# A change to a kernel

A Trainium2 kernel in Tile. Each change is traced through the code before it is run; then its result is given, and at the end why.

## The inputs

From the reference program:

~~~python
D_MODEL = 2048
BATCH = 1
SEQ = 256
DEPTH = 1
GRID_W = 64
CTX_LEN = 256
EPS = 1e-6
MLA_HEADS = 8
MLA_NOPE = 128
MLA_ROPE = 64
MLA_V = 128
MLA_Q_RANK = 512
MLA_KV_RANK = 512
MLA_SCALE = (MLA_NOPE + MLA_ROPE) ** -0.5
ROPE_BASE = 10000.0
NA_HEADS = 4
NA_HEAD_DIM = 128
NA_KH = 8
NA_KW = 16
NA_SCALE = NA_HEAD_DIM ** -0.5
FN_GROUPS = 4
FN_CH = 128
MLA_WIDTH = MLA_HEADS * MLA_V
NA_WIDTH = NA_HEADS * NA_HEAD_DIM
FN_WIDTH = FN_GROUPS * FN_CH
MIX_WIDTH = MLA_WIDTH + NA_WIDTH + FN_WIDTH
IN_SPLITS = (MLA_Q_RANK, MLA_KV_RANK, MLA_ROPE, NA_WIDTH, NA_WIDTH, NA_WIDTH, FN_WIDTH)
IN_COLS = sum(IN_SPLITS)
D_FF = 5632
CONV_W = 3
Q_BLOCK = 128
HEAD_DIM = 64
A_Q_HEADS = 16
A_KV_HEADS = 4
A_GROUP = A_Q_HEADS // A_KV_HEADS
WINDOW = 128
B_HEADS = 16
BLOCK = 128
D_FF_2 = ((8 * D_MODEL // 3 + 255) // 256) * 256
A_Q_W = A_Q_HEADS * HEAD_DIM
A_KV_W = A_KV_HEADS * HEAD_DIM
B_W = B_HEADS * HEAD_DIM
IN_WIDTH = sum(IN_SPLITS_2)
_drawn_inputs = setup_inputs
def setup_inputs(seed=0):
    out = dict(first_inputs(seed))
    for name, value in second_inputs(seed + 1).items():
        if name != "x":
            out[name + "_2"] = value
    return out
def setup_inputs(seed=0):
    import zlib
    import numpy as np
    out = dict(_drawn_inputs(seed))
    spreads = {}
    factors = {'g_attn': 7.577,
     'g_ffn': 3.292,
     'g_q': 8.0,
     'g_kv': 8.0,
     'na_rpb': 8.0,
     'conv_b': 4.058,
     'norm_mix_g_2': 5.144,
     'sink_logits_2': 17.777,
     'norm_ffn_g_2': 4.065,
     'norm_final_g_2': 7.653}
    for name, (base, spread) in spreads.items():
        noise = np.random.default_rng([zlib.crc32(name.encode()), seed]).standard_normal(out[name].shape)
        drawn = base * np.exp(spread * noise) if base else spread * noise
        out[name] = __import__('jax').numpy.asarray(drawn.astype(out[name].dtype))
    for name, factor in factors.items():
        out[name] = (out[name] * factor).astype(out[name].dtype)
    return out
~~~

## The kernel

This version passes the check below. Parts that the changes do not touch are left out, as marked.

~~~python
import numpy as np
import concourse.bass as bass
import concourse.tile as tile
from concourse import mybir
F32 = mybir.dt.float32
F32R = mybir.dt.float32r
AF = mybir.ActivationFunctionType
ALU = mybir.AluOpType
AX = mybir.AxisListType
PSUM = bass.MemoryType.PSUM
P = 128
T = 256
D = 2048
KD = D // P
# ... lines 15 to 26 left out
C_D3, C_M01, C_MNEG, C_TRI, C_NEG1 = 2242, 2626, 2754, 2882, 3010
C_END = 3138
V_B = 0
V_GATTN, V_GFFN, V_GFIN, V_NMIX, V_NFFN, V_NFIN = 96, 112, 128, 144, 160, 176
V_GQ, V_GKV = 192, 196
# ... lines 32 to 54 stand in the diff
            self.u_dma < self.nraw or self.free[self.u_dma - self.nraw]
        ):
            tag, ap, n, cuts = self.units[self.u_dma]
            t = self.rawp.tile([P, 2048], F32, tag="raw", name=f"raw{self.u_dma}")
# ... lines 59 to 142 stand in the diff
    def d1(q):
        for ct in range(16):
# ... lines 145 to 150 stand in the diff
            f1(i)
    for tag, n in (("qa", 8), ("ka", 2), ("va", 2), ("qb", 8), ("kb", 8), ("vb", 8), ("ga", 16)):
        for i in range(n):
            add(tag, a["w" + tag][i], H2)
    for i in range(16):
        add("gb", a["wgb"][i], H2)
        add("ya", a["wya"][i], H2)
# ... lines 158 to 172 left out
def emit(tc, nc, a, dump=lambda name, t: None):
    V, S, PE = nc.vector, nc.scalar, nc.tensor
    open_pools = []
    def pool(name, bufs=1, side="left", space=None):
        kw = dict(name=name, bufs=bufs, reuse_waits="tile")
        if space is not None:
            kw["space"] = space
        else:
            kw["side"] = side
        cm = tc.tile_pool(**kw)
        p = cm.__enter__()
        open_pools.append(cm)
        p_cm[id(p)] = cm
        return p
    p_cm = {}
    def close(p):
        cm = p_cm.pop(id(p))
        open_pools.remove(cm)
        cm.__exit__(None, None, None)
    def mm(out, l, r, start, stop, **kw):
        PE.matmul(out, l, r, start=start, stop=stop, **kw)
    def mm3(out, wh, wl, xh, xl, first, last, **kw):
        PE.matmul(out, wh, xh, start=first, stop=False, **kw)
        PE.matmul(out, wh, xl, start=False, stop=False, **kw)
        PE.matmul(out, wl, xh, start=False, stop=last, **kw)
    cpool = pool("const")
# ... lines 199 to 205 stand in the diff
            try:
                next(bgq[0])
                n -= 1
            except StopIteration:
                bgq.pop(0)
# ... lines 211 to 223 stand in the diff
    nc.gpsimd.dma_start(cst, a["cst"][:, 0:C_PERS])
    ident = cst[:, C_ID:C_ID + 128]
    ones = cst[:, C_ONE:C_ONE + 128]
    sel = cst[:, C_SEL:C_SEL + 2]
    vec = cpool.tile([P, V_END], F32, name="vec")
    nc.gpsimd.dma_start(vec, a["vec"])
    sinks = cpool.tile([P, 16], F32, name="sinks")
    nc.gpsimd.dma_start(sinks, a["sinks"].partition_broadcast(P))
    modc = cpool.tile([P, 64], F32, name="modc")
    small = pool("small", 4)
    keep = pool("keep")
    K8 = keep.tile([P, 8, T], F32R, name="K8")
    def rsqrt_tok(acc, ntt, psp, pstag, name):
        pm = psp.tile([P, 512], F32, tag=pstag, name=f"pm_{name}")
        for t in range(ntt):
            mm(pm[:, t:t + 1], acc[:, t * P:(t + 1) * P], ones[:, 0:1], True, True)
        return pm
    def rsqrt_of(src, n, inv_dim, y):
        m = small.tile([P, 4], F32, tag="rs_m", name="rs_m")
        s = small.tile([P, 4], F32, tag="rs_s", name="rs_s")
        t = small.tile([P, 4], F32, tag="rs_t", name="rs_t")
        m, s, t = m[:, :n], s[:, :n], t[:, :n]
        V.tensor_scalar(m, src, inv_dim, EPS, op0=ALU.mult, op1=ALU.add)
        S.activation(s, m, AF.Sqrt)
        V.reciprocal(y, s)
        V.tensor_tensor(t, y, y, ALU.mult)
        V.tensor_tensor(t, t, m, ALU.mult)
        V.tensor_scalar(t, t, -0.5, 1.5, op0=ALU.mult, op1=ALU.add)
        V.tensor_tensor(y, y, t, ALU.mult)
    def bcast_tok(y, ntt, psp, pstag, name):
        pb = psp.tile([P, 512], F32, tag=pstag, name=f"pb_{name}")
        for t in range(ntt):
            dg = small.tile([P, P], F32, tag="rs_d", name="rs_d", bufs=2)
# ... lines 257 to 269 stand in the diff
    Hh = hp.tile([P, KD, 512], F32R, name="Hh")
    Hl = hp.tile([P, KD, 512], F32R, name="Hl")
    xp = pool("xp", side="right")
    xc = xp.tile([P, KD, 512], F32, name="xc")
    s1 = pool("s1", 2, side="right")
    cvt = s1.tile([P, KD, 2], F32, name="cvt", bufs=1)
    nc.gpsimd.dma_start(cvt, a["cvt"])
    s32 = s1.tile([P, KD, 32], F32, name="s32", bufs=1)
    V.memset(s32, 0.0)
    for q in range(4):
        nc.sync.dma_start(xc[:, 4 * q:4 * q + 4], a["xc"][q])
# ... lines 281 to 292 stand in the diff
            S.activation(accx, xc[:, 0], AF.Square)
        else:
            sq = s1.tile([P, 512], F32, tag="h", name="sq")
            S.activation(sq, xc[:, k], AF.Square)
            V.tensor_tensor(accx, accx, sq, ALU.add)
    yx = small.tile([P, 4], F32, name="yx", bufs=1)
    pm = rsqrt_tok(accx, 4, psS, "s", "x")
    rsqrt_of(pm[:, 0:4], 4, 1.0 / D, yx)
    rxb = s1.tile([P, 512], F32, name="rxb", bufs=1)
# ... lines 302 to 329 stand in the diff
        mm(sps[:, 0:2], gsb[:, 0:128], sel, True, True)
        mm(sps[:, 2:4], gsb[:, 128:256], sel, True, True)
        ab = s1.tile([P, 4], F32, tag="ab", name="ab")
        V.tensor_scalar(ab[:, 0:2], sps[:, 0:2], b1[:, kt:kt + 1], vec[:, V_GATTN + kt:V_GATTN + kt + 1],
                        op0=ALU.add, op1=ALU.mult)
        V.tensor_scalar(ab[:, 2:4], sps[:, 2:4], vec[:, V_B + kt:V_B + kt + 1], None, op0=ALU.add)
        t = s1.tile([P, 512], F32, tag="h", name="xr")
# ... lines 337 to 347 left out
    kr = s2a.tile([P, 512], F32, name="kr")
    qn = s2a.tile([P, 4, T], F32, name="qn")
    kn = s2a.tile([P, 4, 512], F32, name="kn")
    vn = s2a.tile([P, 4, 512], F32, name="vn")
    rqb = s2a.tile([P, T], F32, name="rqb")
    rkb = s2a.tile([P, 512], F32, name="rkb")
    rkt = s2a.tile([P, 8], F32, name="rkt")
    s2f = pool("s2f", side="right")
    fT = s2f.tile([P, 4, T], F32, name="fT")
    rope = s2f.tile([P, 640], F32, name="rope")
# ... lines 358 to 391 stand in the diff
            mm(pm[:, 2 + t:3 + t], acck[:, t * P:(t + 1) * P], ones[:, 0:1], True, True)
# ... lines 393 to 400 stand in the diff
        k = 0
        for c in cuts:
            hi, lo = ws.take(tag)
            base = k
            while k < c:
                j = k - base
                h, l = (xh[k], xl[k]) if isinstance(xh, list) else (xh[:, k, 0:n1], xl[:, k, 0:n1])
                mm3(ps, hi[:, j * P:(j + 1) * P], lo[:, j * P:(j + 1) * P], h, l, k == 0, k == nk - 1)
                k += 1
    def gbank(name):
        return psg.tile([P, 512], F32, tag="g", name=name)
    ps = gbank("ps_kr")
    unit_T(ps, "kr", Hh, Hl, n1=512)
    S.copy(kr, ps)
    bg()
    for i in range(4):
# ... lines 417 to 423 stand in the diff
    for i in range(4):
# ... lines 425 to 441 stand in the diff
            for kk in range(2):
                k = 4 * i + 2 * c + kk
                for t in range(4):
# ... lines 445 to 452 stand in the diff
        else:
            V.tensor_copy(vn[:, t], pv[t])
    bg_all()
    dump("kr", kr)
    dump("fT", fT)
    dump("qn", qn)
    dump("kn", kn)
    dump("vn", vn)
    dump("rkt", rkt)
    close(s2w)
    close(hp)
    s3o = pool("s3o")
    qno = s3o.tile([P, 8, T], F32, name="qno")
    qro = s3o.tile([P, 4, T], F32, name="qro")
# ... lines 467 to 483 stand in the diff
    fp = pool("fp", 2)
    dft = fp.tile([P, 1280], F32, name="dft", bufs=1)
    nc.gpsimd.dma_start(dft, a["cst"][:, C_DFC:C_DFC + 1280])
    wfn = fp.tile([P, 4, P], F32, name="wfn", bufs=1)
# ... lines 488 to 491 left out
    def rotate(src, dst, psp, tag):
        pr = psp.tile([P, 512], F32, tag=tag, name="pr")
        mm(pr[:, 0:T], rotm, src, True, True)
        t1 = fp.tile([P, T], F32, tag="rt", name="rt")
        V.tensor_tensor(t1, pr[:, 0:T], sinb, ALU.mult)
        V.tensor_tensor(dst, src, cosb, ALU.mult)
        V.tensor_tensor(dst, dst, t1, ALU.add)
# ... lines 499 to 505 stand in the diff
            S.copy(sA, pa)
# ... lines 507 to 513 stand in the diff
            sB = fp.tile([P, T], F32, tag="fb", name="fb")
# ... lines 515 to 531 stand in the diff
        return ps.rearrange("p (a t) -> p a t", a=2)
    for u in range(3):
        ws_u = []
# ... lines 535 to 559 stand in the diff
            ps = gbank("ps_uk")
            for k in range(4):
                hi, lo = ws_u[k // 2]
# ... lines 563 to 571 stand in the diff
            ps = gbank("ps_uv")
            for k in range(4):
                hi, lo = ws_u[k // 2]
                o = (k % 2) * 512
# ... lines 576 to 584 stand in the diff
    dump("kno", kno)
# ... lines 586 to 601 stand in the diff
    mna = s4.tile([P, 64], F32, name="mna", bufs=1)
    nc.gpsimd.dma_start(mna, a["cst"][:, C_NA:C_NA + 64])
    for q in range(2):
        V.tensor_tensor(bm[:, q].rearrange("p h (r c) -> p (h r) c", c=64),
                        bm[:, q].rearrange("p h (r c) -> p (h r) c", c=64),
# ... lines 607 to 613 stand in the diff
            mx = small.tile([P, 1], F32, tag="mx", name="mx")
            V.reduce_max(mx, ps, axis=AX.X)
            nm = small.tile([P, 1], F32, tag="nm", name="nm")
            V.tensor_scalar(nm, mx, -scale, None, op0=ALU.mult)
            pr = s4.tile([P, 512], F32, tag="p", name="p")
            sm = small.tile([P, 1], F32, tag="sm", name="sm")
# ... lines 620 to 629 stand in the diff
                st["pt"] = s4.tile([P, 4, T], F32, tag="pt", name="pt", bufs=2)
            S.copy(st["pt"][:, :, qb * P:(qb + 1) * P], pt)
        def f2():
            if qb == 0:
                return
            o = pso.tile([P, 512], F32, tag="o", name="ps_o")
            for k in range(4):
# ... lines 637 to 642 stand in the diff
        for qb in range(2):
            def score(ps, h=h, qb=qb):
                mm(ps, qn[:, h, qb * P:(qb + 1) * P], kn[:, h], True, True)
            tasks.append(softmax_task(score, bm[:, qb, h], 1.0, vn, h, 8 + h, qb, st))
    for h in range(8):
        st = {}
        for qb in range(2):
            def score(ps, h=h, qb=qb):
                o = 64 * (h % 2)
# ... lines 652 to 672 stand in the diff
        nc.gpsimd.dma_start(X[:, 4 * q:4 * q + 4], a["xc"][q][:, :, 0:T])
    acc1 = xres.tile([P, T], F32, name="acc1")
    acc2 = xres.tile([P, T], F32, name="acc2")
    rb = xres.tile([P, T], F32, name="rb")
    rtok = xres.tile([P, 8], F32, name="rtok")
    gt1 = xres.tile([P, 16], F32, name="gt1")
# ... lines 679 to 682 left out
    def accum_sq(acc, src, first, wp, scale=None):
        if first:
            S.activation(acc, src, AF.Square, **({} if scale is None else {"scale": scale}))
        else:
            sq = wp.tile([P, T], F32, tag="sq", name="sq5")
            S.activation(sq, src, AF.Square, **({} if scale is None else {"scale": scale}))
            V.tensor_tensor(acc, acc, sq, ALU.add)
    for ct in range(16):
# ... lines 691 to 698 stand in the diff
            accum_sq(acc1, X[:, c], c == 0, w5)
    dump("X1", X)
    A2 = xres.tile([P, 16], F32, name="A2")
    B2 = xres.tile([P, 16], F32, name="B2")
    gt2 = xres.tile([P, 16], F32, name="gt2")
# ... lines 704 to 719 stand in the diff
    ap_ = pool("actp", 2, side="right")
    w6 = pool("w6", 2, side="right")
    for k in range(KD):
        t = w6.tile([P, T], F32, tag="ht", name="ht")
        V.scalar_tensor_tensor(t, X[:, k], A2[:, k:k + 1], rb, op0=ALU.mult, op1=ALU.mult)
        S.activation(Hh[:, k], t, AF.Identity, bias=B2[:, k:k + 1])
# ... lines 726 to 736 left out
        ps = psg.tile([P, 2, T], F32, tag="g", name="ps_up")
# ... lines 738 to 763 left out
    V.tensor_tensor(gg, vec[:, V_GFIN:V_GFIN + 16], vec[:, V_NMIX:V_NMIX + 16], ALU.mult)
    def finish1(ct):
        accum_sq(acc1, X[:, ct], ct == 0, w6)
        accum_sq(acc2, X[:, ct], ct == 0, w6, scale=vec[:, V_GFIN + ct:V_GFIN + ct + 1])
        g = gg[:, ct:ct + 1]
        S.activation(Hh[:, ct], X[:, ct], AF.Identity, scale=g)
# ... lines 770 to 775 stand in the diff
            ffn1_pair(p)
# ... lines 777 to 796 stand in the diff
    vb_ = bq.tile([P, 2, 1024], F32, name="vb")
    oap = pool("oap", side="right")
# ... lines 799 to 805 stand in the diff
    mneg = cb[:, 512:640]
    tri = cb[:, 640:768]
    neg1 = cb[:, 768:896]
    gap = c8.tile([P, 16, T], F32, name="ga")
# ... lines 810 to 817 stand in the diff
            if ct % 4 == 3:
                yield
    def proj_T(tag, n, dst, scale=None):
        for i in range(n):
# ... lines 822 to 827 stand in the diff
                else:
                    V.scalar_tensor_tensor(dst[:, i - 1:i + 1], gate2(ps), scale, bc2(rb), op0=ALU.mult, op1=ALU.mult)
            bg(1)
# ... lines 831 to 840 stand in the diff
                for kk in range(nk // 2):
                    k = nk * i + (nk // 2) * c + kk
# ... lines 843 to 853 stand in the diff
        o = 64 * half
# ... lines 855 to 861 stand in the diff
            s = w8.tile([P, 384], F32, tag="e0", name="sw")
            V.scalar_tensor_tensor(s, d3, slope, ps[:, 0:384], op0=ALU.mult, op1=ALU.add)
# ... lines 864 to 874 left out
            V.tensor_scalar(s[:, 0:128], s[:, 0:128], sm[:, 0:1], None, op0=ALU.mult)
# ... lines 876 to 882 stand in the diff
            S.copy(t, pt[:, 0:384])
            st["t", half] = t
        def f2():
            if half == 0:
                st["o"] = pso.tile([P, 512], F32, tag="o", name="ps_wo")
            t = st["t", half]
# ... lines 889 to 893 left out
            if half:
                split_out(st["o"][:, 0:T], oah[:, j], oal[:, j])
# ... lines 896 to 898 left out
    def stick_task(j, half, st):
# ... lines 900 to 906 stand in the diff
            e = w8.tile([P, 384], F32, tag="e0", name="ez")
            S.activation(e, z[:, 0:384], AF.Abs)
            S.activation(e, e, AF.Exp, scale=-1.0)
            S.activation(e, e, AF.Ln, bias=1.0)
            V.scalar_tensor_tensor(e, z[:, 0:384], 0.0, e, op0=ALU.max, op1=ALU.add)
            V.tensor_tensor(diag(e), diag(e), bc2(m01), ALU.mult)
# ... lines 913 to 923 left out
        def f2():
            if half == 0:
                st["o"] = pso.tile([P, 512], F32, tag="o", name="ps_so")
# ... lines 927 to 969 left out
    for i in range(16):
# ... lines 971 to 975 left out
        py = psg.tile([P, 2, T], F32, tag="g", name="ps_y")
        for b, (xh, xl) in enumerate(((oah, oal), (obh, obl))):
            hi, lo = ws.take("ya")
# ... lines 979 to 984 left out
    dump("merged", gap)
    close(obp)
    close(oap)
    close(bq)
    for k in range(KD):
        S.copy(Hh[:, k], gap[:, k])
# ... lines 991 to 1001 stand in the diff
    w9 = pool("w9", 2)
    for ct in range(16):
        if ct % 2 == 0:
            ps = psg.tile([P, 2, T], F32, tag="g", name="ps_out2")
        unit_T(ps[:, ct % 2], "out2", Hh, Hl)
# ... lines 1007 to 1016 left out
    ap_ = pool("actp2", 2, side="right")
    w6 = pool("w62", 2, side="right")
    acts = {}
    def ffn2_pair(p):
        q, j = divmod(p, 11)
        ah, al = act_tiles(q)
        ps = psg.tile([P, 2, T], F32, tag="g", name="ps_fin")
        for i in range(2):
# ... lines 1025 to 1031 stand in the diff
        S.activation(sg, u[:, 0], AF.Silu)
        t = w6.tile([P, T], F32, tag="ht", name="at2")
        V.tensor_tensor(t, sg, u[:, 1], ALU.mult)
        S.copy(ah[:, j], t)
        V.tensor_tensor(al[:, j], t, ah[:, j].bitcast(F32), ALU.subtract)
    def down2(q):
        ah, al = act_tiles(q)
        for ct in range(16):
# ... lines 1040 to 1042 left out
            if ct % 2:
                V.tensor_tensor(X[:, ct - 1:ct + 1], ps, X[:, ct - 1:ct + 1], ALU.add)
                if q == 3:
                    accum_sq(acc1, X[:, ct - 1], ct == 1, w6)
                    accum_sq(acc1, X[:, ct], False, w6)
    for p in range(12):
        ffn2_pair(p)
    for q in range(4):
        down2(q)
        for p in range(11 * (q + 1) + 1, min(11 * (q + 2) + 1, 44)):
# ... lines 1053 to 1064 stand in the diff
def constants():
    f4 = np.float32
    c = np.zeros((P, C_END), f4)
# ... lines 1068 to 1075 left out
    pos = np.arange(T)
# ... lines 1077 to 1087 left out
    st = np.clip(w - 8, 0, 48)
# ... lines 1089 to 1137 left out
    uq = w_uq[0].reshape(512, 8, 192)
    d["wuq"] = wide(np.concatenate([uq[:, :, 0:128].reshape(512, 1024), uq[:, :, 128:192].reshape(512, 512)], axis=1), 512, 4)
    ukv = w_ukv[0].reshape(512, 8, 256)
# ... lines 1141 to 1158 left out
    qa = w2[:, 0:1024].reshape(D, 16, 64)
# ... lines 1160 to 1195 left out
~~~

## The check

Each version is built for the chip and then run in the instruction-level simulator with its race detector on. The run must end, and the outputs must be finite and agree with the reference within bounds. A version can fail by a data race, a semaphore race, a deadlock, NaN or inf, wrong values, a read of memory that it has not written, or a refusal by the build. The simulator fills memory that was never written with NaN and refuses most reads of bytes that still belong to an earlier tile. Tile gives a tile its slot at its first write; tiles of one tag take their slots in the order in which the code first writes them, while other ready work may be reordered; a deadlock over slots is found when the kernel is built.

## Change 1, to the kernel above

~~~diff
--- before.py
+++ after.py
@@ -32,23 +32,26 @@
 V_CB = 200
 V_CW = 288
 V_END = 552
+NMAN = 16
 class Stream:
-    def __init__(self, nc, units, rawp, hip, lop, nraw, la):
+    def __init__(self, nc, units, rawp, hip, lop, nraw, la, auto):
+        self.auto = auto
         self.nc, self.units = nc, units
         self.rawp, self.hip, self.lop = rawp, hip, lop
         self.nraw, self.la = nraw, la
         self.u_dma = 0
         self.free = [False] * len(units)
         self.raw = {}
-        self.subs = []
-        self.rawseq = []
+        self.ops = []
+        self.subtag = []
         for u, (tag, ap, n, cuts) in enumerate(units):
             if cuts is None:
-                self.rawseq.append(u)
+                self.ops.append((tag, u, 0, n, True))
                 continue
             for i in range(len(cuts) - 1):
-                self.subs.append((u, cuts[i], cuts[i + 1], i == len(cuts) - 2))
-        self.s_split = self.s_take = self.r_take = 0
+                self.ops.append(("split", u, cuts[i], cuts[i + 1], i == len(cuts) - 2))
+                self.subtag.append(tag)
+        self.pos = self.s_split = self.s_take = 0
         self.ready = {}
     def pump_dma(self):
         while self.u_dma < len(self.units) and (
@@ -59,84 +62,86 @@
             self.nc.sync.dma_start(t[:, :n], ap)
             self.raw[self.u_dma] = t
             self.u_dma += 1
-    def pump_split(self):
+    def release(self, u):
+        self.free[u] = True
+        del self.raw[u]
+        self.pos += 1
         self.pump_dma()
-        while self.s_split < min(self.s_take + self.la, len(self.subs)):
-            u, a, b, last = self.subs[self.s_split]
+    def pump(self):
+        self.pump_dma()
+        while self.pos < len(self.ops):
+            kind, u, a, b, last = self.ops[self.pos]
             if u not in self.raw:
                 break
             raw = self.raw[u]
-            hi = self.hip.tile([P, 1024], F32R, tag="hi", name=f"hi{self.s_split}")
-            lo = self.lop.tile([P, 1024], F32R, tag="lo", name=f"lo{self.s_split}")
-            n = b - a
-            self.nc.scalar.copy(hi[:, :n], raw[:, a:b])
-            self.nc.vector.tensor_tensor(lo[:, :n], raw[:, a:b], hi[:, :n].bitcast(F32), ALU.subtract)
-            self.ready[self.s_split] = (hi, lo)
-            self.s_split += 1
-            if last:
-                self.free[u] = True
-                del self.raw[u]
-                self.pump_dma()
+            if kind == "split":
+                if self.s_split >= self.s_take + self.la:
+                    break
+                hi = self.hip.tile([P, 1024], F32R, tag="hi", name=f"hi{self.s_split}")
+                lo = self.lop.tile([P, 1024], F32R, tag="lo", name=f"lo{self.s_split}")
+                n = b - a
+                self.nc.scalar.copy(hi[:, :n], raw[:, a:b])
+                self.nc.vector.tensor_tensor(lo[:, :n], raw[:, a:b], hi[:, :n].bitcast(F32), ALU.subtract)
+                self.ready[self.s_split] = (hi, lo)
+                self.s_split += 1
+                if last:
+                    self.release(u)
+                else:
+                    self.pos += 1
+            elif kind == "auto":
+                self.auto(raw)
+                self.release(u)
+            else:
+                break
     def take(self, tag):
-        self.pump_split()
+        self.pump()
         s = self.s_take
-        assert self.units[self.subs[s][0]][0] == tag, (tag, self.units[self.subs[s][0]][0])
+        assert self.subtag[s] == tag, (tag, self.subtag[s])
         self.s_take += 1
-        self.pump_split()
+        self.pump()
         return self.ready.pop(s)
     def take_raw(self, tag):
-        self.pump_split()
-        u = self.rawseq[self.r_take]
-        assert self.units[u][0] == tag, (tag, self.units[u][0])
+        self.pump()
+        kind, u, a, b, last = self.ops[self.pos]
+        assert kind == tag, (kind, tag)
         return self.raw[u]
     def done_raw(self):
-        u = self.rawseq[self.r_take]
-        self.r_take += 1
-        self.free[u] = True
-        del self.raw[u]
-        self.pump_dma()
+        self.release(self.ops[self.pos][1])
+        self.pump()
 def plan(a):
     units = []
     def add(tag, ap, cuts):
         units.append((tag, ap, cuts[-1] if cuts else ap.shape[-1], cuts))
     H2 = (0, 1024, 2048)
     HQ = (0, 768, 1408)
-    mods = [("mod", a["wmt"][i]) for i in range(64)]
-    def mod(n):
+    mods = [a["wmt"][i] for i in range(64)]
+    def mod(n, tag="auto"):
         for _ in range(n):
-            if mods:
-                units.append((mods[0][0], mods[0][1], 2048, None))
-                mods.pop(0)
+            units.append((tag, mods.pop(0), 2048, None))
     for kt in range(KD):
         add("wma", a["wma"][kt, 0], None)
         add("wma", a["wma"][kt, 1], None)
         if kt % 2 == 0:
             add("win1", a["win1"][kt // 2], H2)
     add("kr", a["wkr"], H2)
-    for i in range(4):
-        add("f", a["wf"][i], H2)
-        mod(1)
-    for i in range(4):
-        add("qn", a["wqn"][i], H2)
-        mod(1)
-    for i in range(4):
-        add("kn", a["wkn"][i], H2)
-        mod(2)
-    for i in range(4):
-        add("vn", a["wvn"][i], H2)
-        mod(2)
+    mod(1)
+    for tag, n, m in (("f", 4, 1), ("qn", 4, 1), ("kn", 4, 4), ("vn", 4, 4)):
+        for i in range(n):
+            add(tag, a["w" + tag][i], H2)
+            if m == 4:
+                mod(2)
+            elif i % 2:
+                mod(1)
     for i in range(3):
         add("uq", a["wuq"][i], H2)
-        mod(1)
     for i in range(4):
         add("ukv", a["wukv"][i], H2)
-        mod(2)
-    for i in range(16):
         mod(1)
+    mod(NMAN, "man")
     for i in range(16):
         add("out", a["wout"][i], H2)
-        mod(1)
-    assert not mods
+        if i % 2 and len(mods) > 16:
+            mod(1)
     def f1(p):
         add("up", a["wup"][2 * p], H2)
         add("up", a["wup"][2 * p + 1], H2)
@@ -145,6 +150,9 @@
             add("down", a["wdown"][q, ct], HQ)
     for i in range(12):
         f1(i)
+        if mods:
+            mod(min(2, len(mods)))
+    assert not mods
     for q in range(4):
         d1(q)
         for i in range(11 * (q + 1) + 1, min(11 * (q + 2) + 1, 44)):
@@ -199,7 +207,7 @@
     wraw = pool("wraw", 4)
     whi = pool("whi", 4)
     wlo = pool("wlo", 4)
-    ws = Stream(nc, plan(a), wraw, whi, wlo, 4, 3)
+    ws = Stream(nc, plan(a), wraw, whi, wlo, 4, 3, lambda raw: mod_mac(raw))
     bgq = []
     def bg(n=1):
         while n > 0 and bgq:
@@ -211,13 +219,12 @@
     def bg_all():
         while bgq:
             bg(1)
-    def pipe(tasks):
+    def pipe(tasks, lag=(0, 2, 3)):
         n = len(tasks)
-        depth = max(len(t) for t in tasks)
-        for tick in range(n + depth - 1):
-            for j in range(depth):
-                t = tick - j
-                if 0 <= t < n and j < len(tasks[t]):
+        for tick in range(n + lag[-1]):
+            for j in range(len(lag)):
+                t = tick - lag[j]
+                if 0 <= t < n:
                     tasks[t][j]()
             yield
     cst = cpool.tile([P, C_PERS], F32, name="cst")
@@ -257,13 +264,14 @@
             V.tensor_scalar(dg, ident, y[:, t:t + 1], None, op0=ALU.mult)
             mm(pb[:, t * P:(t + 1) * P], ones, dg, True, True)
         return pb[:, :ntt * P]
+    nmod = [0]
+    def mod_mac(raw):
+        i = nmod[0]
+        nmod[0] += 1
+        V.tensor_tensor_reduce(raw, raw, sb, 1.0, 0.0, ALU.mult, ALU.add, modc[:, i:i + 1])
     def mod_step():
-        raw = ws.take_raw("mod")
-        i = mod_step.i
-        mod_step.i += 1
-        V.tensor_tensor_reduce(raw, raw, sb, 1.0, 0.0, ALU.mult, ALU.add, modc[:, i:i + 1])
+        mod_mac(ws.take_raw("man"))
         ws.done_raw()
-    mod_step.i = 0
     sbp = pool("sbp", side="right")
     sb = sbp.tile([P, D], F32, name="sb")
     hp = pool("hp")
@@ -281,12 +289,35 @@
     ws.pump_dma()
     S.activation(s32[:, :, 0:2], cvt, AF.Silu)
     nc.gpsimd.dma_start(sb, a["crow"].partition_broadcast(P))
-    S.activation(sb, sb, AF.Silu)
-    psA = pool("psA", space=PSUM)
     psG = pool("psG", space=PSUM)
     psS = pool("psS", space=PSUM)
+    psA = pool("psA", space=PSUM)
     pcq = [psA.tile([P, 2, 256], F32, tag=f"cq{i}", name=f"pcq{i}") for i in range(2)]
     pckv = [psA.tile([P, 512], F32, tag=f"ck{i}", name=f"pck{i}") for i in range(4)]
+    def g1a(k):
+        hi, lo = ws.take("win1")
+        for j in range(4):
+            o = pcq[j // 2][:, j % 2]
+            for n, (l, r) in enumerate(((hi, Hh), (hi, Hl), (lo, Hh))):
+                mm(o, l[:, j * P:(j + 1) * P], r[:, k, 0:T], k == 0 and j % 2 == 0 and n == 0,
+                   k == KD - 1 and n == 2, skip_group_check=True)
+        for j in range(4):
+            mm3(pckv[j], hi[:, 512 + j * P:640 + j * P], lo[:, 512 + j * P:640 + j * P], Hh[:, k], Hl[:, k],
+                k == 0, k == KD - 1)
+    def gemv(kt):
+        gps = psG.tile([P, 256], F32, tag="g", name="gps")
+        for half in range(2):
+            raw = ws.take_raw("wma")
+            for kk8 in range(8):
+                kk = half * 8 + kk8
+                c = kk % 4
+                mm(gps[32 * c:32 * c + 32, :], s32[:, kk, :], raw[:, kk8 * 256:(kk8 + 1) * 256],
+                   kk < 4, kk >= 12, tile_position=(0, 32 * c))
+            ws.done_raw()
+        gsb = s1.tile([P, 256], F32, tag="gsb", name="gsb")
+        V.tensor_copy(gsb, gps)
+        return gsb
+    gsb0 = gemv(0)
     accx = s1.tile([P, 512], F32, name="accx", bufs=1)
     for k in range(KD):
         if k == 0:
@@ -302,28 +333,9 @@
     S.copy(rxb, bcast_tok(yx, 4, psS, "s", "x"))
     b1 = s1.tile([P, 16], F32, name="b1", bufs=1)
     V.tensor_scalar(b1, vec[:, V_B + 16:V_B + 32], 1.0, None, op0=ALU.add)
-    def g1a(k):
-        hi, lo = ws.take("win1")
-        for j in range(4):
-            o = pcq[j // 2][:, j % 2]
-            for n, (l, r) in enumerate(((hi, Hh), (hi, Hl), (lo, Hh))):
-                mm(o, l[:, j * P:(j + 1) * P], r[:, k, 0:T], k == 0 and j % 2 == 0 and n == 0,
-                   k == KD - 1 and n == 2, skip_group_check=True)
-        for j in range(4):
-            mm3(pckv[j], hi[:, 512 + j * P:640 + j * P], lo[:, 512 + j * P:640 + j * P], Hh[:, k], Hl[:, k],
-                k == 0, k == KD - 1)
+    S.activation(sb, sb, AF.Silu)
     for kt in range(KD):
-        gps = psG.tile([P, 256], F32, tag="g", name="gps")
-        for half in range(2):
-            raw = ws.take_raw("wma")
-            for kk8 in range(8):
-                kk = half * 8 + kk8
-                c = kk % 4
-                mm(gps[32 * c:32 * c + 32, :], s32[:, kk, :], raw[:, kk8 * 256:(kk8 + 1) * 256],
-                   kk < 4, kk >= 12, tile_position=(0, 32 * c))
-            ws.done_raw()
-        gsb = s1.tile([P, 256], F32, tag="gsb", name="gsb")
-        V.tensor_copy(gsb, gps)
+        gsb = gemv(kt) if kt else gsb0
         if kt:
             g1a(kt - 1)
         sps = psS.tile([P, 512], F32, tag="s", name="sps")
@@ -358,34 +370,31 @@
     nc.gpsimd.dma_start(rope, a["cst"][:, C_COS:C_COS + 640])
     cosb, sinb, rotm = rope[:, 0:256], rope[:, 256:512], rope[:, 512:640]
     s2b = pool("s2b", side="right")
-    cq = s2b.tile([P, 4, T], F32, name="cq")
-    ckv = s2b.tile([P, 4, 512], F32, name="ckv")
-    s2w = pool("s2w", 2, side="right")
-    for i in range(2):
-        S.copy(cq[:, 2 * i:2 * i + 2], pcq[i])
-    for i in range(4):
-        if i % 2:
-            S.copy(ckv[:, i], pckv[i])
-        else:
-            V.tensor_copy(ckv[:, i], pckv[i])
+    cqh, cql = K8[:, 0:4], K8[:, 4:8]
+    ckh = s2b.tile([P, 4, 512], F32R, name="ckh")
+    ckl = s2b.tile([P, 4, 512], F32R, name="ckl")
+    s2w = pool("s2w", 1, side="right")
+    accq = s2w.tile([P, T], F32, name="accq")
+    acck = s2w.tile([P, 512], F32, name="acck")
+    for k in range(4):
+        for src, h, l, acc, v0, n in ((pcq[k // 2][:, k % 2], cqh, cql, accq, V_GQ, T), (pckv[k], ckh, ckl, acck, V_GKV, 512)):
+            g = vec[:, v0 + k:v0 + k + 1]
+            S.activation(h[:, k], src, AF.Identity, scale=g)
+            V.scalar_tensor_tensor(l[:, k], src, g, h[:, k].bitcast(F32), op0=ALU.mult, op1=ALU.subtract)
+            if k == 0:
+                S.activation(acc, src, AF.Square)
+            else:
+                sq = s2w.tile([P, 512], F32, tag="sq", name="sq2", bufs=2)
+                S.activation(sq[:, :n], src, AF.Square)
+                V.tensor_tensor(acc, acc, sq[:, :n], ALU.add)
+    close(psA)
     close(psS)
     close(psG)
-    close(psA)
     psg = pool("psg", 3, space=PSUM)
-    psa = pool("psa", 1, space=PSUM)
-    dump("cq", cq)
-    dump("ckv", ckv)
+    pss = pool("pss", 3, space=PSUM)
+    pso = pool("pso", 2, space=PSUM)
     def latent_norms():
-        accq = s2w.tile([P, T], F32, name="accq", bufs=1)
-        acck = s2w.tile([P, 512], F32, name="acck", bufs=1)
-        for src, acc, n in ((cq, accq, T), (ckv, acck, 512)):
-            S.activation(acc, src[:, 0], AF.Square)
-            for k in range(1, 4):
-                sq = s2w.tile([P, 512], F32, tag="sq", name="sq2")
-                S.activation(sq[:, :n], src[:, k], AF.Square)
-                V.tensor_tensor(acc, acc, sq[:, :n], ALU.add)
-        yield
-        pm = psa.tile([P, 512], F32, tag="a0", name="pmq")
+        pm = pss.tile([P, 512], F32, tag="s", name="pmq")
         for t in range(2):
             mm(pm[:, t:t + 1], accq[:, t * P:(t + 1) * P], ones[:, 0:1], True, True)
         for t in range(4):
@@ -393,8 +402,8 @@
         rsqrt_of(pm[:, 0:4], 4, 1.0 / 512, rkt[:, 0:4])
         rsqrt_of(pm[:, 4:6], 2, 1.0 / 512, rkt[:, 4:6])
         yield
-        S.copy(rqb, bcast_tok(rkt[:, 0:2], 2, psa, "a1", "q"))
-        S.copy(rkb, bcast_tok(rkt[:, 2:6], 4, psa, "a2", "k"))
+        S.copy(rqb, bcast_tok(rkt[:, 0:2], 2, pss, "s", "q"))
+        S.copy(rkb, bcast_tok(rkt[:, 2:6], 4, pss, "s", "k"))
         yield
     bgq.append(latent_norms())
     def unit_T(ps, tag, xh, xl, nk=16, cuts=(8, 16), n1=T):
@@ -417,7 +426,6 @@
         if i % 2 == 0:
             ps = gbank("ps_f")
         unit_T(ps[:, (i % 2) * T:(i % 2 + 1) * T], "f", Hh, Hl)
-        mod_step()
         bg()
         if i % 2:
             S.copy(fT[:, i - 1:i + 1], ps.rearrange("p (a t) -> p a t", a=2))
@@ -425,17 +433,15 @@
         if i % 2 == 0:
             ps = gbank("ps_qn")
         unit_T(ps[:, (i % 2) * T:(i % 2 + 1) * T], "qn", Hh, Hl)
-        mod_step()
         bg()
         if i % 2:
             S.mul(qn[:, i - 1:i + 1], ps.rearrange("p (a t) -> p a t", a=2), NA_SCALE)
     for i in range(4):
         ps = gbank("ps_kn")
         unit_T(ps, "kn", Hh, Hl, n1=512)
-        mod_step()
-        mod_step()
         S.copy(kn[:, i], ps)
-    pv = [psa.tile([P, 512], F32, tag=f"a{t}", name=f"pv{t}") for t in range(4)]
+    pv = [pss.tile([P, 512], F32, tag="s", name=f"pv{t}") for t in range(3)]
+    pv.append(pso.tile([P, 512], F32, tag="o", name="pv3"))
     for i in range(4):
         for c in range(2):
             hi, lo = ws.take("vn")
@@ -445,8 +451,6 @@
                     for n, (l, r) in enumerate(((Hh, hi), (Hh, lo), (Hl, hi))):
                         mm(pv[t], l[:, k, t * P:(t + 1) * P], r[:, kk * 512:(kk + 1) * 512], k == 0 and n == 0,
                            k == 15 and n == 2)
-        mod_step()
-        mod_step()
     for t in range(4):
         if t % 2:
             S.copy(vn[:, t], pv[t])
@@ -467,17 +471,6 @@
     kno = s3o.tile([P, 8, 512], F32, name="kno")
     kro = s3o.tile([P, 512], F32, name="kro")
     vm = s3o.tile([P, 4, 1024], F32, name="vm")
-    s3l = pool("s3l")
-    cqh = s3l.tile([P, 4, T], F32R, name="cqh")
-    cql = s3l.tile([P, 4, T], F32R, name="cql")
-    ckh = s3l.tile([P, 4, 512], F32R, name="ckh")
-    ckl = s3l.tile([P, 4, 512], F32R, name="ckl")
-    for src, h, l, v0 in ((cq, cqh, cql, V_GQ), (ckv, ckh, ckl, V_GKV)):
-        for k in range(4):
-            g = vec[:, v0 + k:v0 + k + 1]
-            S.activation(h[:, k], src[:, k], AF.Identity, scale=g)
-            V.scalar_tensor_tensor(l[:, k], src[:, k], g, h[:, k].bitcast(F32), op0=ALU.mult, op1=ALU.subtract)
-    close(s2b)
     def split_out(ps_ap, h, l, eng_hi=None):
         S.copy(h, ps_ap)
         V.tensor_tensor(l, ps_ap, h.bitcast(F32), ALU.subtract)
@@ -499,7 +492,7 @@
     def fourier(g):
         st = {}
         def a0():
-            pa = psa.tile([P, 2, 256], F32, tag="a0", name="pfa")
+            pa = pss.tile([P, 2, 256], F32, tag="s", name="pfa")
             for t in range(2):
                 mm(pa[:, t], fT[:, g, t * P:(t + 1) * P], dfc, True, True)
             sA = fp.tile([P, 2, 256], F32, tag="fa", name="fa")
@@ -507,7 +500,7 @@
             st["a"] = sA
         def a1():
             sA = st["a"]
-            pb = psa.tile([P, 512], F32, tag="a1", name="pfb")
+            pb = pss.tile([P, 512], F32, tag="s", name="pfb")
             for t in range(2):
                 mm(pb[:, 0:T], sA[:, t, 0:128], dfl[:, t], t == 0, False)
                 mm(pb[:, 0:T], sA[:, t, 128:256], dsl[:, t], False, t == 1)
@@ -515,17 +508,15 @@
             V.tensor_copy(sB, pb[:, 0:T])
             st["b"] = sB
         def a2():
-            pc = psa.tile([P, 512], F32, tag="a2", name="pfc")
+            pc = pso.tile([P, 512], F32, tag="o", name="pfc")
             mm(pc[:, 0:T], wfn[:, g], st["b"], True, True)
             split_out(pc[:, 0:T], K8[:, g], K8[:, 4 + g])
         return [a0, a1, a2]
     def krope():
-        rotate(kr[:, 0:T], kro[:, 0:T], psa, "a3")
+        rotate(kr[:, 0:T], kro[:, 0:T], pso, "o")
         S.copy(kro[:, T:512], kr[:, T:512])
         yield
-    bgq.append(pipe([fourier(g) for g in range(4)]))
     bgq.append(krope())
-    bg(2)
     def bc2(x, n=2):
         return x.unsqueeze(1).to_broadcast([P, n, x.shape[-1]])
     def gate2(ps):
@@ -535,25 +526,28 @@
         for c in range(2):
             hi, lo = ws.take("uq")
             ws_u.append((hi, lo))
-        pss = [gbank("ps_uq") for _ in range(2)]
+        pu = [gbank("ps_uq") for _ in range(2)]
         for j in range(4):
             for k in range(4):
                 hi, lo = ws_u[k // 2]
                 o = (k % 2) * 512 + j * P
-                mm3(pss[j // 2][:, (j % 2) * T:(j % 2 + 1) * T], hi[:, o:o + P], lo[:, o:o + P], cqh[:, k], cql[:, k],
+                mm3(pu[j // 2][:, (j % 2) * T:(j % 2 + 1) * T], hi[:, o:o + P], lo[:, o:o + P], cqh[:, k], cql[:, k],
                     k == 0, k == 3)
             if j % 2:
                 if u < 2:
                     c0 = 4 * u + j - 1
-                    V.tensor_tensor(qno[:, c0:c0 + 2], gate2(pss[j // 2]), bc2(rqb), ALU.mult)
+                    V.tensor_tensor(qno[:, c0:c0 + 2], gate2(pu[j // 2]), bc2(rqb), ALU.mult)
                 else:
-                    V.tensor_tensor(qro[:, j - 1:j + 1], gate2(pss[j // 2]), bc2(rqb), ALU.mult)
-        mod_step()
+                    V.tensor_tensor(qro[:, j - 1:j + 1], gate2(pu[j // 2]), bc2(rqb), ALU.mult)
         bg(2)
-    for j in range(4):
-        rotate_src = fp.tile([P, T], F32, tag="rsrc", name="rsrc")
-        S.copy(rotate_src, qro[:, j])
-        rotate(rotate_src, qro[:, j], psa, "a4")
+    def qrope():
+        for j in range(4):
+            src = fp.tile([P, T], F32, tag="rsrc", name="rsrc")
+            S.copy(src, qro[:, j])
+            rotate(src, qro[:, j], pso, "o")
+            yield
+    bgq.append(qrope())
+    bgq.append(pipe([fourier(g) for g in range(4)]))
     for u in range(2):
         ws_u = [ws.take("ukv") for c in range(2)]
         for j in range(4):
@@ -563,9 +557,7 @@
                 o = (k % 2) * 512 + j * P
                 mm3(ps, hi[:, o:o + P], lo[:, o:o + P], ckh[:, k], ckl[:, k], k == 0, k == 3)
             V.tensor_tensor(kno[:, 4 * u + j], ps, rkb, ALU.mult)
-        mod_step()
-        mod_step()
-        bg(2)
+            bg()
     for u in range(2):
         ws_u = [ws.take("ukv") for c in range(2)]
         for t in range(4):
@@ -576,9 +568,7 @@
                 mm3(ps, ckh[:, k, t * P:(t + 1) * P], ckl[:, k, t * P:(t + 1) * P], hi[:, o:o + 512], lo[:, o:o + 512],
                     k == 0, k == 3)
             S.activation(vm[:, t, u * 512:(u + 1) * 512], ps, AF.Copy, scale=rkt[:, 2 + t:3 + t])
-        mod_step()
-        mod_step()
-        bg(2)
+            bg()
     bg_all()
     dump("qno", qno)
     dump("qro", qro)
@@ -586,16 +576,12 @@
     dump("kro", kro)
     dump("vm", vm)
     close(fp)
-    close(s3l)
+    close(s2b)
     close(s2f)
     op = pool("op", side="right")
     oh = op.tile([P, 12, T], F32R, name="oh")
     ol = op.tile([P, 12, T], F32R, name="ol")
-    close(psa)
-    close(psg)
-    pss_ = pool("pss", 3, space=PSUM)
-    pst = pool("pst", 3, space=PSUM)
-    pso = pool("pso", 2, space=PSUM)
+    S.preload_act_table_set("natural_log_exp_and_others")
     s4 = pool("s4", 3)
     bm = s4.tile([P, 2, 4, 256], F32, name="bm", bufs=1)
     nc.gpsimd.dma_start(bm, a["nab"])
@@ -607,7 +593,7 @@
                         mna.unsqueeze(1).to_broadcast([P, 16, 64]), ALU.add)
     def softmax_task(score, bias, scale, vsrc, h, ocol, qb, st):
         def f0():
-            ps = pss_.tile([P, 512], F32, tag="s", name="ps_s")
+            ps = pss.tile([P, 512], F32, tag="s", name="ps_s")
             score(ps)
             if bias is not None:
                 V.tensor_tensor(ps[:, 0:256], ps[:, 0:256], bias, ALU.add)
@@ -620,10 +606,10 @@
             S.activation(pr, ps, AF.Exp, bias=nm, scale=scale, accum_out=sm)
             rs = small.tile([P, 1], F32, tag="rsm", name="rsm")
             V.reciprocal(rs, sm)
-            V.tensor_scalar(pr, pr, rs, None, op0=ALU.mult)
+            S.mul(pr, pr, rs)
             st["p", qb] = pr
         def f1():
-            pt = pst.tile([P, 4, P], F32, tag="t", name="ps_t")
+            pt = psg.tile([P, 4, P], F32, tag="g", name="ps_t")
             for k in range(4):
                 PE.transpose(pt[:, k], st["p", qb][:, k * P:(k + 1) * P], ident)
             if qb == 0:
@@ -637,6 +623,7 @@
                 mm(o[:, 0:T], vsrc[:, k, h * P:(h + 1) * P], st["pt"][:, k], k == 0, k == 3)
             split_out(o[:, 0:T], oh[:, ocol], ol[:, ocol])
         return [f0, f1, f2]
+    n_man = nmod[0]
     tasks = []
     for h in range(4):
         st = {}
@@ -652,21 +639,14 @@
                 mm(ps, qno[:, h, qb * P:(qb + 1) * P], kno[:, h], True, False)
                 mm(ps, qro[o:o + 64, h // 2, qb * P:(qb + 1) * P], kro[o:o + 64], False, True)
             tasks.append(softmax_task(score, None, MLA_SCALE, vm, h, h, qb, st))
-    n = 0
-    for _ in pipe(tasks):
-        n += 1
-        if n % 3 != 0 and mod_step.i < 51:
+    for n, _ in enumerate(pipe(tasks)):
+        if n % 3 != 0 and nmod[0] < n_man + NMAN:
             mod_step()
-    while mod_step.i < 51:
+    while nmod[0] < n_man + NMAN:
         mod_step()
     dump("oh", oh.bitcast(F32))
     close(s4)
-    close(pso)
-    close(pst)
-    close(pss_)
     close(s3o)
-    psg = pool("psg5", 5, space=PSUM)
-    psa = pool("psa5", 1, space=PSUM)
     xres = pool("xres")
     X = xres.tile([P, KD, T], F32, name="X")
     for q in range(4):
@@ -691,8 +671,6 @@
         if ct % 2 == 0:
             ps = psg.tile([P, 512], F32, tag="g", name="ps_out")
         unit_T(ps[:, (ct % 2) * T:(ct % 2 + 1) * T], "out", o16[0], o16[1])
-        if mod_step.i < 64:
-            mod_step()
         for c in (ct - 1, ct) if ct % 2 else ():
             V.scalar_tensor_tensor(X[:, c], ps[:, (c % 2) * T:(c % 2 + 1) * T], gt1[:, c:c + 1], X[:, c],
                                    op0=ALU.mult, op1=ALU.add)
@@ -704,16 +682,14 @@
     V.tensor_tensor(A2, modc[:, 16:32], vec[:, V_B + 64:V_B + 80], ALU.add)
     V.scalar_tensor_tensor(A2, A2, 1.0, vec[:, V_GFFN:V_GFFN + 16], op0=ALU.add, op1=ALU.mult)
     V.tensor_tensor(B2, modc[:, 32:48], vec[:, V_B + 48:V_B + 64], ALU.add)
-    V.tensor_tensor(gt2, modc[:, 48:64], vec[:, V_B + 80:V_B + 96], ALU.add)
     close(w5)
     close(op)
     close(s2a)
-    close(sbp)
-    def norm_tok(acc, y, extra=None):
-        pm = rsqrt_tok(acc, 2, psa, "a0", "n")
+    def norm_tok(acc, y):
+        pm = rsqrt_tok(acc, 2, pss, "s", "n")
         rsqrt_of(pm[:, 0:2], 2, 1.0 / D, y)
     norm_tok(acc1, rtok[:, 0:2])
-    S.copy(rb, bcast_tok(rtok[:, 0:2], 2, psa, "a1", "n"))
+    S.copy(rb, bcast_tok(rtok[:, 0:2], 2, pso, "o", "n"))
     hp2 = pool("hp2", side="right")
     Hh = hp2.tile([P, KD, T], F32R, name="Hh2")
     Hl = hp2.tile([P, KD, T], F32R, name="Hl2")
@@ -770,6 +746,7 @@
         V.scalar_tensor_tensor(Hl[:, ct], X[:, ct], g, Hh[:, ct].bitcast(F32), op0=ALU.mult, op1=ALU.subtract)
     for p in range(12):
         ffn1_pair(p)
+    V.tensor_tensor(gt2, modc[:, 48:64], vec[:, V_B + 80:V_B + 96], ALU.add)
     for q in range(4):
         down1(q, finish1 if q == 3 else None)
         for p in range(11 * (q + 1) + 1, min(11 * (q + 2) + 1, 44)):
@@ -777,20 +754,20 @@
     dump("X2", X)
     close(w6)
     close(ap_)
-    norm_tok(acc1, rtok[:, 0:2])
-    pm = rsqrt_tok(acc2, 2, psa, "a0", "n2")
-    V.tensor_tensor(rtok[:, 6:8], rtok[:, 0:2], rtok[:, 0:2], ALU.mult)
-    V.tensor_tensor(rtok[:, 6:8], rtok[:, 6:8], pm[:, 0:2], ALU.mult)
-    rsqrt_of(rtok[:, 6:8], 2, 1.0 / D, rtok[:, 2:4])
-    V.tensor_tensor(rtok[:, 2:4], rtok[:, 2:4], rtok[:, 0:2], ALU.mult)
-    S.copy(rb, bcast_tok(rtok[:, 2:4], 2, psa, "a1", "n2"))
-    r1b = xres.tile([P, T], F32, name="r1b")
-    S.copy(r1b, bcast_tok(rtok[:, 0:2], 2, psa, "a1", "n1"))
-    close(psa)
-    close(psg)
-    psg = pool("psg8", 3, space=PSUM)
-    pss_ = pool("pss8", 3, space=PSUM)
-    pso = pool("pso8", 2, space=PSUM)
+    r1b = acc2
+    def norms2():
+        norm_tok(acc1, rtok[:, 0:2])
+        pm = rsqrt_tok(acc2, 2, pss, "s", "n2")
+        V.tensor_tensor(rtok[:, 6:8], rtok[:, 0:2], rtok[:, 0:2], ALU.mult)
+        V.tensor_tensor(rtok[:, 6:8], rtok[:, 6:8], pm[:, 0:2], ALU.mult)
+        rsqrt_of(rtok[:, 6:8], 2, 1.0 / D, rtok[:, 2:4])
+        V.tensor_tensor(rtok[:, 2:4], rtok[:, 2:4], rtok[:, 0:2], ALU.mult)
+        S.preload_act_table_set("natural_log_exp_and_others")
+        yield
+        S.copy(rb, bcast_tok(rtok[:, 2:4], 2, pso, "o", "n2"))
+        S.copy(r1b, bcast_tok(rtok[:, 0:2], 2, pso, "o", "n1"))
+        yield
+    bgq.append(norms2())
     bq = pool("bq", side="right")
     qb_ = bq.tile([P, 8, T], F32, name="qb")
     kb_ = bq.tile([P, 8, T], F32, name="kb")
@@ -799,7 +776,7 @@
     oah = K8
     oal = oap.tile([P, 8, T], F32R, name="oal")
     c8 = pool("c8")
-    cb = c8.tile([P, C_END - C_D3], F32, name="cb")
+    cb = sb[:, 0:C_END - C_D3]
     nc.gpsimd.dma_start(cb, a["cst"][:, C_D3:C_END])
     d3 = cb[:, 0:384]
     m01 = cb[:, 384:512]
@@ -810,8 +787,8 @@
     w8 = pool("w8", 2)
     aq = pool("aq")
     qa_ = aq.tile([P, 8, T], F32, name="qa")
-    ka_ = aq.tile([P, 2, T], F32, name="ka")
-    va_ = aq.tile([P, 2, 256], F32, name="va")
+    ka_ = sb[:, 1024:1536].rearrange("p (c t) -> p c t", t=T)
+    va_ = sb[:, 1536:2048].rearrange("p (c t) -> p c t", t=T)
     def resid2():
         for ct in range(16):
             V.scalar_tensor_tensor(X[:, ct], X[:, ct], vec[:, V_GFIN + ct:V_GFIN + ct + 1], r1b, op0=ALU.mult, op1=ALU.mult)
@@ -822,6 +799,8 @@
             if i % 2 == 0:
                 ps = psg.tile([P, 512], F32, tag="g", name="ps_" + tag)
             unit_T(ps[:, (i % 2) * T:(i % 2 + 1) * T], tag, Hh, Hl)
+            if tag == "qa":
+                bg(1)
             if i % 2:
                 if scale is None:
                     V.tensor_tensor(dst[:, i - 1:i + 1], gate2(ps), bc2(rb), ALU.mult)
@@ -831,10 +810,10 @@
     def proj_N(tag, ncol, nu, dst, c0):
         nk = 16 // nu
         if ncol == 512:
-            pss = [psg.tile([P, 512], F32, tag="g", name="ps_" + tag) for t in range(2)]
+            pn = [psg.tile([P, 512], F32, tag="g", name="ps_" + tag) for t in range(2)]
         else:
             one = psg.tile([P, 512], F32, tag="g", name="ps_" + tag)
-            pss = [one[:, 0:256], one[:, 256:512]]
+            pn = [one[:, 0:256], one[:, 256:512]]
         for i in range(nu):
             for c in range(2):
                 hi, lo = ws.take(tag)
@@ -843,11 +822,11 @@
                     for t in range(2):
                         for n, (l, r) in enumerate(((Hh, hi), (Hh, lo), (Hl, hi))):
                             st = k == 0 and n == 0 and (ncol == 512 or t == 0)
-                            mm(pss[t], l[:, k, t * P:(t + 1) * P], r[:, kk * ncol:(kk + 1) * ncol], st,
+                            mm(pn[t], l[:, k, t * P:(t + 1) * P], r[:, kk * ncol:(kk + 1) * ncol], st,
                                k == 15 and n == 2, skip_group_check=True)
             bg(1)
         for t in range(2):
-            S.activation(dst[:, t, c0:c0 + ncol], pss[t], AF.Copy, scale=rtok[:, 2 + t:3 + t])
+            S.activation(dst[:, t, c0:c0 + ncol], pn[t], AF.Copy, scale=rtok[:, 2 + t:3 + t])
     def win_task(j, half, st):
         h = HPAIRS[j][half]
         kv = h // 4
@@ -855,7 +834,7 @@
         slope = float(np.float32(2.0 ** (-(h + 1) / 2)))
         sk = sinks[:, h:h + 1]
         def f0():
-            ps = pss_.tile([P, 512], F32, tag="s", name="ps_w")
+            ps = pss.tile([P, 512], F32, tag="s", name="ps_w")
             kk = ka_[o:o + 64, kv // 2]
             mm(ps[:, 0:128], qa_[o:o + 64, j, 0:128], kk[:, 0:128], True, True)
             mm(ps[:, 128:384], qa_[o:o + 64, j, 128:256], kk, True, True)
@@ -876,7 +855,7 @@
             V.tensor_scalar(s[:, 128:384], s[:, 128:384], sm[:, 1:2], None, op0=ALU.mult)
             st["s", half] = s
         def f1():
-            pt = pss_.tile([P, 512], F32, tag="s", name="ps_wt")
+            pt = pss.tile([P, 512], F32, tag="s", name="ps_wt")
             for b in range(3):
                 PE.transpose(pt[:, b * P:(b + 1) * P], st["s", half][:, b * P:(b + 1) * P], ident)
             t = w8.tile([P, 384], F32, tag="e1", name="pw")
@@ -900,7 +879,7 @@
         h = 2 * j + half
         o = 64 * half
         def f0():
-            z = pss_.tile([P, 512], F32, tag="s", name="ps_z")
+            z = pss.tile([P, 512], F32, tag="s", name="ps_z")
             st["z", half] = z
             mm(z[:, 0:256], kb_[o:o + 64, j, 0:128], qb_[o:o + 64, j], True, True)
             mm(z[:, 256:384], kb_[o:o + 64, j, 128:256], qb_[o:o + 64, j, 128:256], False, True, skip_group_check=True)
@@ -991,11 +970,6 @@
         V.tensor_tensor(Hl[:, k], gap[:, k], Hh[:, k].bitcast(F32), ALU.subtract)
     close(w8)
     close(c8)
-    close(pso)
-    close(pss_)
-    close(psg)
-    psg = pool("psg9", 5, space=PSUM)
-    psa = pool("psa9", 1, space=PSUM)
     hp3 = pool("hp3")
     H3h = hp3.tile([P, KD, T], F32R, name="H3h")
     H3l = hp3.tile([P, KD, T], F32R, name="H3l")
@@ -1025,7 +999,7 @@
             unit_T(ps[:, i], "fin", H3h, H3l)
         if p == 0:
             norm_tok(acc1, rtok[:, 4:6])
-            S.copy(rb, bcast_tok(rtok[:, 4:6], 2, psa, "a1", "n3"))
+            S.copy(rb, bcast_tok(rtok[:, 4:6], 2, pso, "o", "n3"))
         u = w6.tile([P, 2, T], F32, tag="u", name="u2")
         V.tensor_tensor(u, ps, bc2(rb), ALU.mult)
         sg = w6.tile([P, T], F32, tag="sg", name="sg2")
@@ -1053,12 +1027,12 @@
             ffn2_pair(p)
     dump("X4", X)
     norm_tok(acc1, rtok[:, 4:6])
-    S.copy(rb, bcast_tok(rtok[:, 4:6], 2, psa, "a1", "n4"))
+    S.copy(rb, bcast_tok(rtok[:, 4:6], 2, pso, "o", "n4"))
     for ct in range(16):
         V.scalar_tensor_tensor(X[:, ct], X[:, ct], vec[:, V_NFIN + ct:V_NFIN + ct + 1], rb, op0=ALU.mult, op1=ALU.mult)
         if ct % 4 == 3:
             nc.sync.dma_start(a["out"][:, ct - 3:ct + 1], X[:, ct - 3:ct + 1])
-    for p in (w6, ap_, hp3, psa, psg):
+    for p in (w6, ap_, hp3):
         close(p)
     while open_pools:
         open_pools.pop().__exit__(None, None, None)
~~~

### Trace

**1. Hunks, in order.**
- a. `Stream`: one ordered list `ops` of split, raw and `auto` entries on pool `wraw` (4 slots).
- b. `plan`: the 64 mod units are redistributed, 16 tagged `man`, the rest `auto`.
- c. `pipe` gets `lag=(0, 2, 3)`.
- d. `mod_mac` reads `sb` and writes `modc[:, i]`.
- e. PSUM pools open as psG, psS, psA; `gemv(0)` is hoisted; the Silu on `sb` moves later.
- f. `cqh, cql` become `K8[:, 0:4]`, `K8[:, 4:8]`; hi/lo and squares are read straight from `pcq`, `pckv`; new pools pss(3), pso(2) beside psg(3).
- g. Users of `psa` move to tags `s` and `o`; `pv` takes three `s` tiles and one `o` tile.
- h. `qrope` and the fourier pipe are queued after the `uq` loop; `close(s2b)` moves later.
- i. Table preload; `S.mul(pr, pr, rs)`; the softmax `pt` uses tag `g`.
- j. `gt2` moves; `sbp` stays open; `norms2` runs in the background; `r1b = acc2`.
- k. `cb`, `ka_`, `va_` become views of `sb`; an extra `bg(1)` for `qa`; renames; pool closes removed.

**2. Does the plan consume 64 mod units?** kr 1, f 2, qn 2, kn 8, vn 8, ukv 4 gives 25. `man` gives 41, leaving 23. In `out`, odd i = 1..13 take 7 and leave 16; at i = 15 `len(mods) > 16` is false. The `f1` loop takes 2 each for i = 0..7, so `assert not mods` holds.

**3. Stream order.** `take_raw("wma")` needs every earlier split emitted. The plan runs wma0 (2 units), win1[0] (2 subs), wma1, wma2, win1[1], wma3. Both subs of win1[0] split with `s_split` 0, 1 < 0+3. Before `gemv(3)`, `g1a(0)` and `g1a(1)` have run, so `s_take` = 2 and subs 2, 3 < 5 split. The pattern repeats every two trips.

At the latest, `take` of the last `ukv` sub pumps through the `auto` unit behind it and stops at `man`. So `n_man` = 25, and the manual steps end at 41. Each `done_raw` pumps before the next `take_raw`.

**4. Is `sb` ready for the first `auto`?** The kr subs are numbers 16 and 17. Splitting 17 needs `s_take + 3 > 17`, which is reached in `g1a(14)`, inside the kt loop. The Silu on `sb` is emitted before that loop, so the read follows the write.

**5. `modc` reads against writes.** `gt1` is computed in left-out lines near 679; columns 0..40 are written by then. `A2` and `B2` read 16:48, and column 47 is the unit behind `out[13]`, emitted before `out[14]` is split. The look-ahead reaches `up[0]`, with no mod unit missing. `gt2` reads 48:64; column 63 follows `f1(7)` and is emitted before pair 8's weights are split, so it is written before the line after the 12 pairs. Its reader `down1` is left out; its call comes after the write.

**6. PSUM count.** psg 3 + pss 3 + pso 2 = 8 banks, after psA, psS and psG close in reverse order of opening. `pfa` and `ps_t` are 2 KiB, one bank each. Line 392 fills `pm[:, 2:6]` from `acck`, unchanged.

`latent_norms` has two yields, and `bg()` runs after kr and after f0. All three of its `s` tiles are therefore consumed before `pv` takes the three slots. The `pv` tiles are copied out before any later `s` or `o` tile is allocated. ScalarE and VectorE reads of one `pcq` tile are ordered by Tile's bank tracking.

**7. K8 aliasing.** `cqh` and `cql` are last read in the `uq` loop. Fourier's `split_out` into `K8` is queued only after that loop, so the overwrite follows the reads in program order. During `uq`, `bgq` holds only `krope`. `bg_all()` finishes `qrope` and fourier before attention reads `qro`.

**8. Does the new lag exhaust a tag?** Fourier: `fa` has 2 slots. fa0 is written at tick 0 and fa1 at tick 1. At tick 2, `a0(2)` writes fa2 with `S.copy` before `a1(0)` is emitted, so three are live in program order.

fa2's write waits for the release of fa0, whose readers are the matmuls of `a1(0)` into `pfb`. Those need an `s` slot. pfa0 and pfa1 were released by their copies, pfa2 holds one slot, so `pfb` gets one. Their inputs fa0, `dfl` and `dsl` do not depend on fa2. Tile may reorder ready work, and in any case the waiting `S.copy` does not hold the matmuls on PE, so `a1(0)` runs and frees fa0.

Tick 3: pfa3 takes an `s` slot, and fa3 waits for `a1(1)`. With pfa2 and pfa3 both held, one slot of three remains. pfb0 is released by `V.tensor_copy(sB, ...)` into `fb`, which has 2 free slots. `a1(0)` frees fa0, fa2's copy then frees pfa2, and `a1(1)` proceeds. fb1 and fb0 fit; fb2 at tick 4 follows `a2(0)` of tick 3. No cycle forms.

Softmax: `p` has 3 slots. p(t) is written at tick t and read at tick t+2, so three are live, which fits. `pt` has 2: head h is written at ticks 2h+2 and 2h+3 and read at 2h+4, where head h+1 starts, so two are live.

The window and stick pipes are called in left-out lines, and their lag argument is not visible. With the default lag, `e0` (2 slots) in `win_task` has the same three-live pattern. Its reader f1 needs an `s` tile: the ps of task t+2 holds one slot, and pt(t) takes another. In `stick_task` z stays live from f0 to f1, so z0, z1 and z2 could hold all three `s` slots; f1 is left out, and whether it allocates `s` cannot be determined.

**9. `sb` views.** `cb` is 896 columns, 0:896, clear of `ka_` at 1024:1536 and `va_` at 1536:2048. The DMA into `cb` follows the last `mod_mac`, within one tracked tile. `va_` is [P, 2, 256] and both halves are written by `proj_N`.

**10. `norms2`.** In `proj_T("qa")`, i = 0 runs the extra `bg(1)` (first segment) and the trailing `bg(1)` (`rb`, `r1b`). The first read of `rb` is at i = 1. `r1b = acc2` is written after `rsqrt_tok(acc2, ...)` has read it. `resid2` is queued behind `norms2` or later; the call order of the projections is left out, and the plan lists `qa` first.

**11. Space and pool order.** `sb` staying live adds 8 KiB, offset by `cb`, `ka_` and `va_` (3.5 + 2 + 2 KiB). In stage 2, `s2b` grows from 12 to 16 KiB while `s2w` holds 1 + 2 + 4 KiB as before. In stage 3, `s3l` (24 KiB) is gone. The FFN stage carries 7 KiB more (8 for `sb` less 1 for the dropped `r1b` tile), and its total cannot be formed. Right-side closes run s2w, s2b, s2f in reverse order of opening.

**12. Weighing.** No printed line gives a certain fault. The open risks are a slot deadlock from the longer lag in the partly hidden stick and window tasks, and the extra SBUF in the FFN stage. The riskiest new access is `split_out(pc[:, 0:T], K8[:, g], K8[:, 4 + g])` over `cqh` and `cql`, closed by placing `bgq.append(pipe([fourier(g) ...]))` after the `uq` loop. The forecast is a pass.

Verdict before the run: it passes the check (chance of passing: 57 in 100).

### Result

The version deadlocked.

~~~text
DeadlockException: Deadlock detected!
Tile hi60_2673 (needed by I-2675, InstTensorCopy from kernel.py::83) is waiting for a slot of tag 'hi' of pool 'whi' (bufs=4); all of that tag's slots are held by hi56_2543, hi57_2599, hi58_2608, hi59_2664.
Tile raw89_2769 (needed by I-2770, InstDMACopy from kernel.py::62) is waiting for a slot of tag 'raw' of pool 'wraw' (bufs=4); all of that tag's slots are held by raw85_2603, raw86_2606, raw87_2668, raw88_2671.
If the tiles on a line above must be live at the same time, raise bufs= for their tag or give some of them another tag.
  line 1164, in kernel: with tile.TileContext(nc) as tc:
~~~

## Why change 1 failed

Another version passed the same check. Against the failing version:

~~~diff
--- before.py
+++ after.py
@@ -52,6 +52,7 @@
                 self.ops.append(("split", u, cuts[i], cuts[i + 1], i == len(cuts) - 2))
                 self.subtag.append(tag)
         self.pos = self.s_split = self.s_take = 0
+        self.held = 0
         self.ready = {}
     def pump_dma(self):
         while self.u_dma < len(self.units) and (
@@ -93,13 +94,17 @@
                 self.release(u)
             else:
                 break
-    def take(self, tag):
+    def take(self, tag, n=1):
+        self.s_take += self.held
+        self.held = n - 1
         self.pump()
         s = self.s_take
         assert self.subtag[s] == tag, (tag, self.subtag[s])
         self.s_take += 1
         self.pump()
-        return self.ready.pop(s)
+        if n == 1:
+            return self.ready.pop(s)
+        return [self.ready.pop(s + i) for i in range(n)]
     def take_raw(self, tag):
         self.pump()
         kind, u, a, b, last = self.ops[self.pos]
@@ -522,10 +527,7 @@
     def gate2(ps):
         return ps.rearrange("p (a t) -> p a t", a=2)
     for u in range(3):
-        ws_u = []
-        for c in range(2):
-            hi, lo = ws.take("uq")
-            ws_u.append((hi, lo))
+        ws_u = ws.take("uq", 2)
         pu = [gbank("ps_uq") for _ in range(2)]
         for j in range(4):
             for k in range(4):
@@ -549,7 +551,7 @@
     bgq.append(qrope())
     bgq.append(pipe([fourier(g) for g in range(4)]))
     for u in range(2):
-        ws_u = [ws.take("ukv") for c in range(2)]
+        ws_u = ws.take("ukv", 2)
         for j in range(4):
             ps = gbank("ps_uk")
             for k in range(4):
@@ -559,7 +561,7 @@
             V.tensor_tensor(kno[:, 4 * u + j], ps, rkb, ALU.mult)
             bg()
     for u in range(2):
-        ws_u = [ws.take("ukv") for c in range(2)]
+        ws_u = ws.take("ukv", 2)
         for t in range(4):
             ps = gbank("ps_uv")
             for k in range(4):
~~~

Tag `hi` has four slots (`pool("whi", 4)`) and `la` is 3. By the code, `take` advances `s_take` at once, and `pump` splits while `s_split < s_take + la`. The `ukv` subs start at 56 (16+2+8+8+8+8+6). `[ws.take("ukv") for c in range(2)]` brings `s_take` to 58, so hi60 is emitted while hi56 to hi59 are unread: five tiles, as the message lists.

Releasing hi56 needs four `ps_uk` tiles through three `g` slots. The fourth waits for the `kno` evacuation, emitted after the `lo` subtraction that reads hi60; `qrope`'s `S.copy` also follows the hi60 copy. One of these likely closes the cycle; the message names neither, and it lists no tile waiting on `g`. The `uq` loop also reaches five, but uses two banks and needs no later evacuation. raw89 is a consequence: raw85 holds subs 60 and 61.

The double take stands in the passing kernel. There `mod(2)` after each `ukv` unit stayed unfreed until `mod_step()`, so `pump_dma` withheld sub 60's unit and `if u not in self.raw: break` stopped the split. `auto` units free themselves inside `pump`.

The repair's `take(tag, n)` advances `s_take` by one and defers the rest through `self.held`. `ws.take("ukv", 2)` then splits only to 59. That cures the over-allocation.

On a chip. The build stops while the instructions are being ordered, so no program exists and nothing reaches a chip.

The trace in hindsight. No step counted live `hi` tiles. Step 1a named only `wraw`. Step 3 came near the place, "`take` of the last `ukv` sub pumps through the `auto` unit behind it", but there checked only where the pump stops and the count of manual steps. It did not ask how far the split now runs ahead of the reads. Running the two takes at sub 56 against `s_take + la` gives 60, five tiles in four slots, and comparing the old `mod(2)` plus `mod_step()` with `auto` shows the lost brake. All of these lines were printed. Step 12's "No printed line gives a certain fault" followed from that gap.

Step 8 used "Tile may reorder ready work", which the check itself states; but this kernel is emitted under `tc.manual_schedule()`, where each engine issues in the written order, so nothing could be reordered around hi60. The lag and the FFN space, the risks named in step 12, are unchanged in the version that passed, so neither failed the check. Step 11 omitted that `s2b` (16 KiB) now stays open through stage 3.

To carry over. When a change alters when a prefetching stream frees its staging units, recount live tiles per tag at every place that takes several items before reading any: under `tc.manual_schedule()`, where each engine issues in the written order, items held plus look-ahead must fit `bufs` wherever releasing the held items needs an evacuation emitted after the split that waits for a slot, on an engine that the split also uses. Check whether an unfreed unit was what limited the look-ahead before.
